# A change to a kernel

A Trainium2 kernel in raw Bass. Each change is traced through the code before it is run; then its result is given, and at the end why.

## The inputs

From the reference program:

~~~python
D_MODEL = 1024
BATCH = 1
SEQ = 1024
DEPTH = 1
HEAD_DIM = 64
SWA_Q_HEADS = 8
SWA_KV_HEADS = 2
SWA_GROUP = SWA_Q_HEADS // SWA_KV_HEADS
WINDOW = 128
SWA_BLOCK = 128
DIFF_HEADS = 4
DIFF_QBLOCK = 128
ROPE_THETA = 10000.0
N_EXPERTS = 32
TOP_K = 4
D_FF = D_MODEL
SWIGLU_LIMIT = 7.0
SWIGLU_ALPHA = 1.702
MOE_BLOCK = 128
RMS_EPS = 1e-5
SWA_Q_W = SWA_Q_HEADS * HEAD_DIM
SWA_KV_W = SWA_KV_HEADS * HEAD_DIM
DIFF_QK_W = DIFF_HEADS * 2 * HEAD_DIM
DIFF_V_W = DIFF_HEADS * 2 * HEAD_DIM
IN_SPLITS = (SWA_Q_W, SWA_KV_W, SWA_KV_W, DIFF_QK_W, DIFF_QK_W, DIFF_V_W, D_MODEL, D_MODEL)
IN_WIDTH = sum(IN_SPLITS)
kernel_name = "hybrid_swa_sink_diffattn_gated_moe"
_drawn_inputs = setup_inputs
def setup_inputs(seed: int = 0) -> dict:
    key = jax.random.key(seed)
    ks = jax.random.split(key, 22)
    n = lambda k, shape, s: jax.random.normal(k, shape, jnp.float32) * s
    L, D, E, F = DEPTH, D_MODEL, N_EXPERTS, D_FF
    return {
        "x": n(ks[0], (BATCH, SEQ, D), 1.0),
        "attn_norm_g": 1.0 + n(ks[1], (L, D), 0.01),
        "w_in": n(ks[2], (L, D, IN_WIDTH), D ** -0.5),
        "b_in": n(ks[3], (L, IN_WIDTH), 0.02),
        "swa_sinks": n(ks[4], (L, SWA_Q_HEADS), 0.5),
        "diff_lambda_q1": n(ks[5], (L, HEAD_DIM), 0.1),
        "diff_lambda_k1": n(ks[6], (L, HEAD_DIM), 0.1),
        "diff_lambda_q2": n(ks[7], (L, HEAD_DIM), 0.1),
        "diff_lambda_k2": n(ks[8], (L, HEAD_DIM), 0.1),
        "diff_subln_g": 1.0 + n(ks[9], (L, 2 * HEAD_DIM), 0.01),
        "w_swa_out": n(ks[10], (L, SWA_Q_W, D), SWA_Q_W ** -0.5),
        "w_diff_out": n(ks[11], (L, DIFF_V_W, D), DIFF_V_W ** -0.5),
        "w_o": n(ks[12], (L, D, D), D ** -0.5),
        "ffn_norm_g": 1.0 + n(ks[13], (L, D), 0.01),
        "router_w": n(ks[14], (L, D, E), D ** -0.5),
        "router_b": n(ks[15], (L, E), 0.01),
        "w1": n(ks[16], (L, E, D, 2 * F), D ** -0.5),
        "b1": n(ks[17], (L, E, 2 * F), 0.01),
        "w2": n(ks[18], (L, E, F, D), F ** -0.5),
        "b2": n(ks[19], (L, E, D), 0.01),
        "final_norm_g": 1.0 + n(ks[20], (D,), 0.01),
    }
def setup_inputs(seed=0):
    import zlib
    import numpy as np
    out = dict(_drawn_inputs(seed))
    spreads = {}
    factors = {'swa_sinks': 7.391,
     'diff_lambda_q1': 29.08,
     'diff_subln_g': 7.894,
     'b1': 8.0,
     'b2': 46.537,
     'final_norm_g': 200.0,
     'ffn_norm_g': 2.922,
     'router_b': 8.872}
    for name, (base, spread) in spreads.items():
        noise = np.random.default_rng([zlib.crc32(name.encode()), seed]).standard_normal(out[name].shape)
        drawn = base * np.exp(spread * noise) if base else spread * noise
        out[name] = __import__('jax').numpy.asarray(drawn.astype(out[name].dtype))
    for name, factor in factors.items():
        out[name] = (out[name] * factor).astype(out[name].dtype)
    return out
~~~

## The kernel

This version passes the check below. Parts that the changes do not touch are left out, as marked.

~~~python
import numpy as np
from contextlib import ExitStack
import concourse.bass as bass
from concourse import mybir
F32 = mybir.dt.float32
BF16 = mybir.dt.bfloat16
I32 = mybir.dt.int32
U32 = mybir.dt.uint32
ALU = mybir.AluOpType
ACT = mybir.ActivationFunctionType
AX = mybir.AxisListType
P = 128
D = 1024
S = 1024
NT = S // P
KD = D // P
# ... lines 17 to 19 left out
NEXP, TOPK = 32, 4
FF = 1024
EPS = 1e-5
ATT_SCALE = HD ** -0.5
# ... lines 24 to 35 left out
    before = np.where(k > q, 0.0, NEG).astype(np.float32)
# ... lines 37 to 45 left out
def keys_of(unit):
    kind, i, _ = unit
    if kind == "diff":
        return list(range(i + 1))
    return [i - 1, i] if i else [0]
def program(nc, a, debug=None):
    with ExitStack() as kept:
# ... lines 53 to 61 stand in the diff
    ctx = ExitStack()
    with ctx:
        def sb(name, shape, dt=F32):
            return ctx.enter_context(nc.sbuf_tensor(name, shape, dt))
        def sem(name):
            return ctx.enter_context(nc.semaphore(name))
        pair = [ctx.enter_context(nc.psum_tensor(f"pair{i}", [P, 1024], F32)) for i in range(2)]
        bank = [pair[i // 2][:, 512 * (i % 2):512 * (i % 2 + 1)] for i in range(4)]
        bank += [ctx.enter_context(nc.psum_tensor(f"bank{i}", [P, 512], F32))[:, :] for i in range(4, 8)]
        ident, causal, band = tabs_s[:, 0:P], tabs_s[:, 2 * P:3 * P], tabs_s[:, P:3 * P]
# ... lines 72 to 90 left out
        reg_p = reg_r[:, 0:8192]
        reg_w = reg_r[:, 8192:16384]
        reg_kv = reg_r[:, 16384:]
        reg_g = sb("reg_g", [P, 2048])
        hT = reg_h[:, :].rearrange("p (k n) -> p k n", k=KD)
        x2 = reg_h[:, :].rearrange("p (t n) -> p t n", t=NT)
# ... lines 97 to 119 left out
        early_in, late_in = sem("early_in"), sem("late_in")
        x_in = [sem("x_in0"), sem("x_in1")]
        rms_ready = sem("rms_ready")
        h_ready = sem("h_ready")
        h_turned = sem("h_turned")
        hT_act, hT_dve = sem("hT_act"), sem("hT_dve")
        w_in_s = [sem("w_in0"), sem("w_in1")]
        proj_done, proj_taken = sem("proj_done"), sem("proj_taken")
        rope_ready, rope_turned, qk_stored = sem("rope_ready"), sem("rope_turned"), sem("qk_stored")
        lam_dot, lam_exp = sem("lam_dot"), sem("lam_exp")
        score_ready, max_ready, exp_ready = sem("score_ready"), sem("max_ready"), sem("exp_ready")
        mix_ready, p_turned = sem("mix_ready"), sem("p_turned")
        pT_act, pT_dve = sem("pT_act"), sem("pT_dve")
        pv_ready, o_taken = sem("pv_ready"), sem("o_taken")
        subln_rms, subln_done = sem("subln_rms"), sem("subln_done")
        o_turned, oaT_ready, obT_ready = sem("o_turned"), sem("oaT_ready"), sem("obT_ready")
# ... lines 136 to 142 stand in the diff
        NPROJ = len(CHUNKS) * NT
        block = ctx.enter_context(nc.Block())
        @block.sync
        def _(sp):
            sp.dma_start(tabs_s[:, :], tabs_d).then_inc(early_in, 16)
            sp.dma_start(g1_b, a["attn_norm_g"][0].partition_broadcast(P)).then_inc(early_in, 16)
# ... lines 149 to 167 left out
            with nc.allow_non_contiguous_dma(reason="2048 gate biases, one for a partition"):
# ... lines 169 to 188 left out
            sp.dma_start(w_sd[:, 1, :, :], a["w_diff_out"][0].rearrange("(j p) n -> p j n", p=P)).then_inc(wsd_in, 16)
            for g in range(2, 4):
                load_gate(g)
            sp.dma_start(wo_s, a["w_o"][0].rearrange("(k p) n -> p k n", p=P)).then_inc(wo_in, 16)
            for g in range(4, 2 * KD):
# ... lines 194 to 200 stand in the diff
                act.wait_ge(x_in[t % 2], 16 * (t // 2 + 1))
                act.activation(junk, xin[t % 2], ACT.Square, accum_out=ss1[:, t:t + 1])
                act.drain()
                act.activation(rms1[:, t:t + 1], ss1[:, t:t + 1], ACT.Sqrt, bias=eps_c, scale=1.0 / D).then_inc(rms_ready, 1)
            def store_h(t):
                act.wait_ge(h_turned, 2 * t + 1)
                act.activation(hT[:, 0:4, t * P:(t + 1) * P], bank[4 + 2 * (t % 2)][:, :].rearrange("p (k n) -> p k n", k=4),
                               ACT.Copy).then_inc(hT_act, 1)
            act.wait_ge(lam_dot, 1)
            def store_qk(n):
# ... lines 211 to 214 left out
                if c == 1:
                    act.activation(kaT[:, blk], b[:, 0:P], ACT.Copy).then_inc(qk_stored, 1)
                else:
                    dst = {0: qaT, 2: qbT, 3: kbT}[c]
                    act.activation(dst[:, :, blk], b[:, :].rearrange("p (j n) -> p j n", j=4), ACT.Copy).then_inc(qk_stored, 1)
            for t in range(NT + 1):
                if t < NT:
                    norm_rms(t)
# ... lines 223 to 229 left out
            act.activation(lam_e, lam_s, ACT.Exp).then_inc(lam_exp, 1)
            def exps(u):
                kind, i, j = UNITS[u]
                n = len(keys_of(UNITS[u])) * P
                for c in range(2):
# ... lines 235 to 238 left out
                    act.activation(probs[u % 2][c][:, 0:n], pair[c][:, 0:n], ACT.Exp, bias=nm[:, s:s + 1],
                                   scale=ATT_SCALE, accum_out=lsum[:, s:s + 1]).then_inc(exp_ready, 1)
                    if kind == "swa":
                        head = j + 4 * c
                        act.activation(sink_e[:, s:s + 1], sinks[:, head:head + 1], ACT.Exp, bias=nm[:, s:s + 1]).then_inc(exp_ready, 1)
            def store_p(u):
# ... lines 245 to 250 left out
                act.activation(pT[u % 2][:, 0:w], bank[4][:, 0:w], ACT.Copy).then_inc(pT_act, 1)
# ... lines 252 to 258 left out
            act.activation(rmsb, ssb, ACT.Sqrt, bias=eps_c, scale=1.0 / (2 * HD)).then_inc(subln_rms, 1)
            for i in range(NT):
                act.wait_ge(o_turned, 2 * i + 1)
                act.activation(qaT[:, :, i * P:(i + 1) * P], bank[2 * (i % 2)][:, :].rearrange("p (j n) -> p j n", j=4),
                               ACT.Copy).then_inc(oaT_ready, 1)
            for s in range(4 * KD):
# ... lines 265 to 268 left out
                act.activation(sg[(s // 2) % 2][br], bank[br][:, :], ACT.Sigmoid,
                               bias=gate_bias[:, 8 * br + d:8 * br + d + 1]).then_inc(gate_sig, 1)
        @block.vector
        def _(dve):
            dve.memset(eps_c, EPS).then_inc(lam_dot, 1)
            def norm(t):
# ... lines 275 to 279 left out
                dve.scalar_tensor_tensor(out=hn[t % 2], in0=xin[t % 2], scalar=rstd1[:, t:t + 1], in1=g1_b,
                                         op0=ALU.mult, op1=ALU.mult).then_inc(h_ready, 1)
# ... lines 282 to 285 left out
            def bias_and_rope(n):
# ... lines 287 to 304 left out
                for h in range(2):
                    dve.tensor_tensor(rv[:, :, h, :], xv[:, :, 1 - h, :],
                                      sv[:, h, :].unsqueeze(1).to_broadcast([P, heads, HD // 2]), ALU.mult)
                dve.drain()
                dve.tensor_tensor(x[:, 0:w].rearrange("p (h e) -> p h e", h=heads), x[:, 0:w].rearrange("p (h e) -> p h e", h=heads),
                                  cos_s[:, t, :].unsqueeze(1).to_broadcast([P, heads, HD]), ALU.mult)
# ... lines 311 to 330 left out
            for n in range(2):
                dve.tensor_tensor_reduce(junk_o[:, n * HD:(n + 1) * HD], lamv[:, 2 * n * HD:(2 * n + 1) * HD],
                                         lamv[:, (2 * n + 1) * HD:(2 * n + 2) * HD], 1.0, 0.0, ALU.mult, ALU.add,
                                         lam_s[:, n:n + 1]).then_inc(lam_dot, 1)
            dve.tensor_scalar(neg_sinks, sinks, -1.0, None, ALU.mult)
            dve.tensor_scalar(subln[:, :], subln[:, :], 1.0 - LAM_INIT, None, ALU.mult)
# ... lines 337 to 340 left out
            def maxima(u):
                kind, i, j = UNITS[u]
                keys = keys_of(UNITS[u])
                for c in range(2):
# ... lines 345 to 353 left out
                    if kind == "swa":
                        head = j + 4 * c
                        dve.tensor_scalar(nm[:, s:s + 1], mx[:, s:s + 1], -ATT_SCALE, neg_sinks[:, head:head + 1],
                                          ALU.mult, ALU.min).then_inc(max_ready, 1)
                    elif n > masked:
                        dve.tensor_scalar(nm[:, s:s + 1], mx[:, s:s + 1], coef[:, c:c + 1], -ATT_SCALE, ALU.max, ALU.mult).then_inc(max_ready, 1)
                    else:
                        dve.tensor_scalar(nm[:, s:s + 1], mx[:, s:s + 1], -ATT_SCALE, None, ALU.mult).then_inc(max_ready, 1)
            def exp_count(u):
                return 2 * u + 2 * units_before("swa", u)
            def mix(u):
# ... lines 365 to 376 left out
                dve.scalar_tensor_tensor(out=coef[:, 0:1], in0=lsum[:, s:s + 1], scalar=neg_lam, in1=r[:, 1:2],
                                         op0=ALU.mult, op1=ALU.mult)
                dve.drain()
                pr = probs[u % 2]
                dve.scalar_tensor_tensor(out=pr[0][:, 0:n], in0=pr[1][:, 0:n], scalar=coef[:, 0:1], in1=pr[0][:, 0:n],
                                         op0=ALU.mult, op1=ALU.add).then_inc(mix_ready, 1)
# ... lines 383 to 391 left out
            def finish(u):
# ... lines 393 to 396 left out
                if kind == "swa":
                    for c in range(2):
                        ins = dve.tensor_scalar(oan[:, i, j, c * HD:(c + 1) * HD], o[:, c * HD:(c + 1) * HD], r[:, c:c + 1], None, ALU.mult)
                    ins.then_inc(o_taken, 1)
                else:
                    dve.tensor_scalar(obn[:, i, j, :], o[:, 0:P], r[:, 0:1], None, ALU.mult)
                    dve.drain()
                    dve.tensor_tensor_reduce(junk_o, obn[:, i, j, :], obn[:, i, j, :], 1.0, 0.0, ALU.mult, ALU.add,
# ... lines 405 to 417 left out
            for i in range(NT):
                o = obn[:, i, :, :]
                dve.tensor_tensor(o, o, rstdb[:, 4 * i:4 * i + 4].unsqueeze(2).to_broadcast([P, 4, P]), ALU.mult)
                dve.drain()
                dve.tensor_tensor(o, o, subln[:, :].unsqueeze(1).to_broadcast([P, 4, P]), ALU.mult).then_inc(subln_done, 1)
# ... lines 423 to 430 left out
            for m in range(2 * KD):
                d, half = m // 2, m % 2
                for br in range(2):
# ... lines 434 to 436 left out
                    ins = dve.tensor_tensor(g, g, bank[2 + br + 2 * (m % 2)], ALU.mult)
# ... lines 438 to 440 left out
        def _(pe):
# ... lines 442 to 499 left out
            def turn_p(u):
# ... lines 501 to 515 left out
                if ins is None:
                    pe.drain()
                    pe.sem_inc(p_turned, 1)
# ... lines 519 to 582 left out
                        pe.wait_ge(mix_done, m - 1)
                    oT = (qaT, qbT)[br]
                    for j in range(4):
                        ins = pe.matmul(bank[2 + br + 2 * (m % 2)], w_sd[:, br, j, d * P:(d + 1) * P], oT[:, j, tok],
                                        start=(j == 0), stop=(j == 3))
                    ins.then_inc(y_ready, 1)
# ... lines 589 to 595 stand in the diff
ROWS = S + CAP
PIECES = 4
PC = FF // PIECES
SWIGLU_LIMIT, SWIGLU_ALPHA = 7.0, 1.702
def expert_constants():
    p = np.arange(P)
    f = np.zeros((P, 640), np.float32)
    f[:, 0:CAP] = np.arange(CAP)[None, :]
    f[:, 384:387] = S + p[:, None] + P * np.arange(CT)[None, :]
    f[:CANDS, 387] = CAP * (1 + p[:CANDS] // NEXP)
# ... lines 606 to 609 left out
    b = np.zeros((P, 256 + 8 * 6 + 1), np.float32)
    b[:, 0:128] = (p[:, None] < p[None, :])
    b[:, 128:256] = 1.0
    g = b[:, 256:304].reshape(P, 8, 6)
    g[:, :, 0] = np.arange(8)[None, :]
    g[:, :, 1] = p[:, None]
# ... lines 616 to 622 stand in the diff
    ident = tabs_s[:, 0:P]
    xn_d = nc.dram_tensor("xn_rows", [ROWS, D], F32, kind="Internal").ap()
    acc_d = nc.dram_tensor("acc_rows", [ROWS, D], F32, kind="Internal").ap()
    with ExitStack() as ctx:
        def sb(name, shape, dt=F32):
            return ctx.enter_context(nc.sbuf_tensor(name, shape, dt))
        def sem(name):
            return ctx.enter_context(nc.semaphore(name))
        bank = [ctx.enter_context(nc.psum_tensor(f"xbank{i}", [P, 512], F32)) for i in range(8)]
        x2 = reg_h[:, :].rearrange("p (t n) -> p t n", t=NT)
        w1r = reg_r[:, 0:16384].rearrange("p (q k h c) -> p q k h c", q=PIECES, k=KD, h=2)
        w2r = reg_r[:, 16384:].rearrange("p (q k c) -> p q k c", q=PIECES, k=KD)
        mixT = reg_r[:, 8192:16384].rearrange("p (k n) -> p k n", k=KD)
        wo_s = reg_r[:, 16384:].rearrange("p (k n) -> p k n", k=KD)
        xg = sb("xg", [P, CT, D])
        xT = sb("xT", [P, KD, CAP])
        actT = sb("actT", [P, KD, CAP])
        yT = sb("yT", [P, KD, CAP])
        yrow = sb("yrow", [P, CT, D])
# ... lines 642 to 650 left out
        onehot = sb("onehot", [P, NT, CAP], BF16)
        at = 0
        gl = [reg_h[:, at + n * CAP:at + (n + 1) * CAP] for n in range(2)]
        ul = [reg_h[:, at + (2 + n) * CAP:at + (3 + n) * CAP] for n in range(2)]
        sg = [reg_h[:, at + (4 + n) * CAP:at + (5 + n) * CAP] for n in range(2)]
        xgf, xTf, actf, yTf, yrf = (v[:, :, :].rearrange("p a b -> p (a b)") for v in (xg, xT, actT, yT, yrow))
# ... lines 657 to 668 left out
        hot = yrf[:, 512:640].rearrange("p (k e) -> p k e", k=TOPK)
# ... lines 670 to 676 left out
        iota_s = fcs[:, 0:CAP]
# ... lines 678 to 682 left out
        gcur = bcs[:, 256:304].rearrange("p (t v) -> p t v", t=NT)
# ... lines 684 to 686 left out
        top = sm[:, 32:96].rearrange("p (t k) -> p t k", t=NT)
        topi = sm[:, 96:160].bitcast(U32).rearrange("p (t k) -> p t k", t=NT)
        topf = sm[:, 160:192].rearrange("p (t k) -> p t k", t=NT)
        ex = sm[:, 192:224].rearrange("p (t k) -> p t k", t=NT)
        ntop, exs, rexs = sm[:, 224:232], sm[:, 232:240], sm[:, 240:248]
# ... lines 692 to 697 left out
        idxs, gates_s = sm[:, 336:339].bitcast(I32), sm[:, 340:343]
        ss3, rms3, rstd3 = sm[:, 352:360], sm[:, 360:368], sm[:, 368:376]
        spare = sm[0:1, 384:400]
        route_in, xn_out, acc_out, zero_out = sem("route_in"), [sem("xn_out0"), sem("xn_out1")], sem("acc_out"), sem("zero_out")
        setup, order_in = sem("setup"), sem("order_in")
        rms2_ready, xn_ready, xn_turned, xnT_act, xnT_dve = (sem(n) for n in ("rms2_ready", "xn_ready", "xn_turned", "xnT_act", "xnT_dve"))
        logits_done, logits_taken, top_ready, ex_ready, mask_ready = (sem(n) for n in ("logits_done", "logits_taken", "top_ready", "ex_ready", "mask_ready"))
        count_done, flag_ready, pos_done, cand_ready, list_done, list_ready = (
            sem(n) for n in ("count_done", "flag_ready", "pos_done", "cand_ready", "list_done", "list_ready"))
        gt_done, gt_taken, b2_done, acc_ready = (sem(n) for n in ("gt_done", "gt_taken", "b2_done", "acc_ready"))
        b1_turned, b1_taken = sem("b1_turned"), sem("b1_taken")
        w1_in = [sem(f"w1_in{q}") for q in range(PIECES)]
        w2_in = [sem(f"w2_in{q}") for q in range(PIECES)]
        o_proj, x2_done = sem("o_proj"), sem("x2_done")
        hot_ready, slots_done, slots_ready = sem("hot_ready"), sem("slots_done"), sem("slots_ready")
        rows_in, waits_taken = sem("rows_in"), sem("waits_taken")
        x_turned, xT_act, xT_dve = sem("x_turned"), sem("xT_act"), sem("xT_dve")
        up_done, up_taken, gate_ready, sig_ready, act_ready = (sem(n) for n in ("up_done", "up_taken", "gate_min", "sig_ready", "act_ready"))
        down_done, down_taken = sem("down_done"), sem("down_taken")
        y_turned, yrow_act, yrow_dve, sslots_ready, rows_added = (
            sem(n) for n in ("y_turned", "yrow_act", "yrow_dve", "sslots_ready", "rows_added"))
        f_g = sem("f_g")
        f_in, f_rms, f_ready, f_out = [sem(f"f_in{t}") for t in range(NT)], sem("f_rms"), sem("f_ready"), sem("f_out")
        fin = [v[:, n * D:(n + 1) * D] for v in (xgf, xTf, actf) for n in range(3)][:NT]
        fin_g, fin_junk = yTf[:, 0:D], yrf[:, 0:D]
        def by_slots(eng, count, body):
# ... lines 724 to 732 left out
            choose(VARIANTS)
# ... lines 734 to 741 left out
        def item(eng, what, i):
            return eng.value_load(listi[0:1, what, bass.ds(i, 1)], min_val=0, max_val=(NEXP - 1, CAP)[what])
# ... lines 744 to 749 left out
        block = ctx.enter_context(nc.Block())
# ... lines 751 to 799 left out
        def _(pool):
# ... lines 801 to 805 left out
            def gather(i_next, n):
                def rows(tiles):
                    pool.wait_ge(slots_ready, i_next + 1)
                    if not (isinstance(i_next, int) and i_next == 0):
                        pool.wait_ge(x_turned, CT * 2 * i_next)
# ... lines 811 to 817 left out
            def scatter(i, n):
                def rows(tiles):
                    pool.wait_ge(sslots_ready, i + 1)
                    pool.wait_ge(yrow_act, CT * (i + 1) + 1)
                    pool.wait_ge(yrow_dve, CT * (i + 1) + 1)
                    take_waits(2 * i + 3)
                    for m in range(tiles):
                        pool.indirect_dma_start(out=acc_d, out_offset=bass.IndirectOffsetOnAxis(ap=idxs[:, m:m + 1].bitcast(U32), axis=0),
                                                in_=yrow[:, m, :], in_offset=None, compute_op=ALU.add).then_inc(rows_added, 16)
# ... lines 827 to 837 left out
            with pool.Fori(0, EXTRA) as i:
                with pool.If(i < n_items):
                    n_now, n_next = item(pool, 1, i), item(pool, 1, i + 2)
                    gather(i + 2, n_next)
                    scatter(i, n_now)
        @block.scalar
        def _(act):
            act.wait_ge(setup, 1)
            def norm_rms(t):
                act.wait_ge(x2_done, 2 * (t + 1))
                act.activation(junk, x2[:, t, :], ACT.Square, accum_out=ss2[:, t:t + 1])
                act.drain()
                act.activation(rms2[:, t:t + 1], ss2[:, t:t + 1], ACT.Sqrt, bias=eps_c, scale=1.0 / D).then_inc(rms2_ready, 1)
            def store_xn(t):
                act.wait_ge(xn_turned, 2 * t + 1)
# ... lines 853 to 866 stand in the diff
            act.activation(gT[:, 0:512], bank[4][0:NEXP, :], ACT.Copy)
            act.activation(gT[:, 512:1024], bank[5][0:NEXP, :], ACT.Copy).then_inc(gt_taken, 1)
            def turn_x(i_next, n):
# ... lines 870 to 878 stand in the diff
                    for f in range(KD):
                        act.wait_ge(gate_ready, i * KD + (f + 1))
                        act.activation(sg[f % 2][:, 0:nv], gl[f % 2][:, 0:nv], ACT.Sigmoid, scale=SWIGLU_ALPHA).then_inc(sig_ready, 1)
                by_slots(act, n, body)
            def store_y(i, n):
                def body(nv):
                    for d in range(KD):
                        act.wait_ge(down_done, i * KD + (d + 1))
                        act.activation(yT[:, d, 0:nv], bank[4 + d % 2][:, 0:nv], ACT.Copy).then_inc(down_taken, 1)
                by_slots(act, n, body)
            def weigh_y(i, n):
                def tiles(nt):
# ... lines 891 to 899 stand in the diff
            turn_x(0, item(act, 1, 0))
            with act.Fori(0, EXTRA) as i:
                with act.If(i < n_items):
                    n_now, n_next = item(act, 1, i), item(act, 1, i + 1)
                    sigmoids(i, n_now)
                    turn_x(i + 1, n_next)
                    store_y(i, n_now)
                    weigh_y(i, n_now)
            for t in range(NT):
                act.wait_ge(f_in[t], 16)
                act.activation(fin_junk, fin[t], ACT.Square, accum_out=ss3[:, t:t + 1])
                act.drain()
                act.activation(rms3[:, t:t + 1], ss3[:, t:t + 1], ACT.Sqrt, bias=eps_c, scale=1.0 / D).then_inc(f_rms, 1)
        @block.vector
        def _(dve):
            dve.memset(eps_c, EPS).then_inc(setup, 1)
            dve.memset(zero, 0.0).then_inc(setup, 1)
# ... lines 917 to 922 stand in the diff
                    dve.tensor_tensor(v, v, bank[2 + half][:, :], ALU.add).then_inc(x2_done, 1)
            def norm(t):
                dve.wait_ge(rms2_ready, t + 1)
                dve.reciprocal(rstd2[:, t:t + 1], rms2[:, t:t + 1])
                dve.drain()
# ... lines 928 to 930 left out
                dve.scalar_tensor_tensor(out=xn[t % 2], in0=x2[:, t, :], scalar=rstd2[:, t:t + 1], in1=g2_b,
                                         op0=ALU.mult, op1=ALU.mult).then_inc(xn_ready, 1)
            def store_xn(t):
                dve.wait_ge(xn_turned, 2 * t + 2)
                if t >= 2:
                    dve.wait_ge(logits_done, t - 1)
                dve.tensor_copy(xnT[t % 2][:, 4:8, :], bank[5 + 2 * (t % 2)][:, :].rearrange("p (k n) -> p k n", k=4)).then_inc(xnT_dve, 1)
            def best(t):
# ... lines 939 to 941 left out
                dve.max(top[:, t, :], lg[:, t, :])
                dve.drain()
                dve.max_index(topi[:, t, :], top[:, t, :], lg[:, t, :])
                dve.tensor_scalar(ntop[:, t:t + 1], top[:, t, 0:1], -1.0, None, ALU.mult)
                dve.drain()
                dve.tensor_copy(topf[:, t, :], topi[:, t, 0:TOPK]).then_inc(top_ready, 1)
            def gate(t):
                dve.wait_ge(ex_ready, t + 1)
                dve.reciprocal(rexs[:, t:t + 1], exs[:, t:t + 1])
                dve.drain()
                dve.tensor_scalar(ex[:, t, :], ex[:, t, :], rexs[:, t:t + 1], None, ALU.mult)
                for k in range(TOPK):
                    dve.tensor_scalar(hot[:, k, :], iota_e, topf[:, t, k:k + 1], None, ALU.is_equal)
                dve.drain()
                dve.tensor_tensor(maskf[:, t, :], hot[:, 0, :], hot[:, 1, :], ALU.add)
                dve.tensor_scalar(gates[:, t, :], hot[:, 0, :], ex[:, t, 0:1], None, ALU.mult)
                for k in range(1, TOPK):
                    dve.drain()
                    if k >= 2:
                        dve.tensor_tensor(maskf[:, t, :], maskf[:, t, :], hot[:, k, :], ALU.add)
                    dve.scalar_tensor_tensor(out=gates[:, t, :], in0=hot[:, k, :], scalar=ex[:, t, k:k + 1], in1=gates[:, t, :],
                                             op0=ALU.mult, op1=ALU.add)
# ... lines 964 to 980 stand in the diff
            dve.tensor_tensor(gres, gv, gparts[:, :, :, 0], ALU.subtract)
            dve.drain()
            dve.tensor_copy(gparts[:, :, :, 1], gres)
            dve.drain()
            dve.tensor_tensor(gres2, gres, gparts[:, :, :, 1], ALU.subtract)
# ... lines 986 to 991 left out
            dve.tensor_tensor(rv, rv, maskf, ALU.mult)
# ... lines 993 to 997 left out
            dve.tensor_scalar(lists[:, 1, 0:NEXP], bank[2][:, 256:256 + NEXP], float(CAP), None, ALU.min)
# ... lines 999 to 1001 left out
            dve.tensor_scalar(cand_v[0:CANDS, 0, :], ones_f[0:CANDS, :], cand_exp, None, ALU.mult)
            dve.tensor_scalar(cand_v[0:CANDS, 2, :], ones_f[0:CANDS, :], cand_first, None, ALU.mult)
            dve.tensor_scalar(cand_n, cand_n, cand_first, float(CAP), ALU.subtract, ALU.min)
            dve.drain()
            dve.tensor_scalar(cand_v[0:CANDS, 1, :], ones_f[0:CANDS, :], cand_n, None, ALU.mult).then_inc(flag_ready, 1)
# ... lines 1007 to 1010 left out
            dve.tensor_scalar(cand_hot[0:CANDS, :], iota_e[0:CANDS, 0:NLIST - NEXP], cand_pos, cand_flag, ALU.is_equal, ALU.mult).then_inc(cand_ready, 1)
# ... lines 1012 to 1015 left out
            def slots(i_next, cond=None):
                e = item(dve, 0, i_next)
                dve.tensor_copy(rk0, rankm[:, bass.ds(e, 1), :].rearrange("p o t -> p (o t)"))
                dve.tensor_copy(basec, lists[:, 2, bass.ds(i_next, 1)])
                dve.tensor_copy(gcur[:, :, 3:6], gparts[:, bass.ds(e, 1), :, :].rearrange("p o t v -> p (o t) v"))
                dve.drain()
                dve.tensor_scalar(rk, rk0, basec, None, ALU.subtract)
                dve.drain()
                for t in range(NT):
                    ins = dve.tensor_scalar(onehot[:, t, :], iota_s, rk[:, t:t + 1], None, ALU.is_equal)
# ... lines 1026 to 1032 stand in the diff
                dve.drain()
                dve.tensor_tensor(padf, padf, unused_row, ALU.mult)
                dve.tensor_tensor(idxf, idxf, v[:, :, 1], ALU.add)
                dve.tensor_tensor(gateg, gateg, v[:, :, 4], ALU.add)
                dve.drain()
                dve.tensor_tensor(gateg, gateg, v[:, :, 5], ALU.add)
                dve.tensor_tensor(idxf, idxf, padf, ALU.add)
                dve.drain()
                if not (isinstance(i_next, int) and i_next == 0):
                    dve.wait_ge(rows_in, 16 * CT * i_next)
                dve.tensor_copy(idxg, idxf).then_inc(slots_ready, 1)
            def turn_x(i_next, n):
# ... lines 1045 to 1053 stand in the diff
                    for f in range(KD):
                        b = 2 * (f % 2)
                        g, u, s = gl[f % 2][:, 0:nv], ul[f % 2][:, 0:nv], sg[f % 2][:, 0:nv]
                        dve.wait_ge(up_done, i * KD + (f + 1))
                        dve.tensor_scalar(g, bank[b][:, 0:nv], b1c[:, f:f + 1], SWIGLU_LIMIT, ALU.add, ALU.min).then_inc(gate_ready, 1)
                        dve.tensor_scalar(u, bank[b + 1][:, 0:nv], b1c[:, KD + f:KD + f + 1], SWIGLU_LIMIT, ALU.add, ALU.min).then_inc(up_taken, 1)
# ... lines 1060 to 1062 left out
                        dve.wait_ge(sig_ready, i * KD + (f + 1))
                        dve.tensor_tensor(u, u, g, ALU.mult)
                        dve.drain()
                        dve.tensor_tensor(actT[:, f, 0:nv], u, s, ALU.mult).then_inc(act_ready, 1)
                by_slots(dve, n, body)
            def weigh_y(i, n):
# ... lines 1069 to 1077 stand in the diff
                dve.tensor_copy(b1c, b1T[:, bass.ds(e, 1), :].rearrange("p o f -> p (o f)"))
                dve.drain()
            def pass_on():
                dve.tensor_copy(idxa, idxg)
                dve.tensor_copy(gatea, gateg)
                dve.drain()
            def keep_slots(i):
                dve.wait_ge(rows_added, 16 * CT * i + 16)
                dve.tensor_copy(idxs, idxa)
                dve.tensor_copy(gates_s, gatea).then_inc(sslots_ready, 1)
                dve.drain()
            n_items = items(dve)
            dve.sem_inc(yrow_dve, 1)
            slots(0)
# ... lines 1092 to 1097 left out
            turn_x(0, item(dve, 1, 0))
            dve.wait_ge(zero_out, 32 * CT)
            dve.memset(yT[:, :, :], 0.0)
            pass_on()
            slots(1)
            read_slots(1)
            dve.wait_ge(b1_taken, 1)
            bias(0)
            dve.wait_ge(acc_out, 16 * NT)
# ... lines 1107 to 1119 stand in the diff
                dve.wait_ge(f_rms, t + 1)
                dve.reciprocal(rstd3[:, t:t + 1], rms3[:, t:t + 1])
                dve.drain()
                dve.scalar_tensor_tensor(out=fin[t], in0=fin[t], scalar=rstd3[:, t:t + 1], in1=fin_g,
                                         op0=ALU.mult, op1=ALU.mult).then_inc(f_ready, 1)
        @block.tensor
        def _(pe):
# ... lines 1127 to 1180 left out
            w = NLIST - NEXP
            for v in range(3):
                ins = pe.matmul(bank[1][:, v * w:(v + 1) * w], cand_v[0:CANDS, v, :], cand_hot[0:CANDS, :], start=True, stop=True)
            ins.then_inc(list_done, 1)
            def slots(i_next):
# ... lines 1186 to 1192 stand in the diff
                pe.wait_ge(rows_in, (i_next + 1) * 16 * CT)
                def tiles(nt):
                    for m in range(nt):
                        if m == 1 and not isinstance(i_next, int):
                            pe.wait_ge(up_taken, i_next * KD - 1)
                        if m == 2:
                            pe.wait_ge(xT_act, i_next * CT + 1)
                            pe.wait_ge(xT_dve, i_next * CT + 1)
# ... lines 1201 to 1215 stand in the diff
                        if c == 0:
                            pe.wait_ge(w1_in[q], (i + 1) * 32)
                        b = 2 * (f % 2)
                        if f >= 2:
                            pe.wait_ge(up_taken, i * KD + (f - 1))
                        for h in range(2):
                            for k in range(KD):
                                ins = pe.matmul(bank[b + h][:, 0:nv], w1r[:, q, k, h, c:c + P], xT[:, k, 0:nv], start=(k == 0), stop=(k == KD - 1))
                        ins.then_inc(up_done, 1)
# ... lines 1225 to 1230 stand in the diff
                        if c == 0:
                            pe.wait_ge(w2_in[q], (i + 1) * 16)
                        if d >= 2:
                            pe.wait_ge(down_taken, i * KD + (d - 1))
                        for k in range(KD):
                            ins = pe.matmul(bank[4 + d % 2][:, 0:nv], w2r[:, q, k, c:c + P], actT[:, k, 0:nv], start=(k == 0), stop=(k == KD - 1))
                        ins.then_inc(down_done, 1)
                by_slots(pe, n, body)
            def turn_y(i, n):
                pe.wait_ge(down_taken, (i + 1) * KD)
                def tiles(nt):
                    for m in range(nt):
                        if m == 2:
                            pe.wait_ge(yrow_act, i * CT + 2)
                            pe.wait_ge(yrow_dve, i * CT + 2)
# ... lines 1246 to 1255 stand in the diff
            pe.wait_ge(gt_taken, 1)
            for n in range(2 * NT):
                t, half = n // 2, n % 2
                if n >= 2:
                    pe.wait_ge(acc_ready, n - 1)
                pe.matmul(bank[6 + n % 2][:, :], gT[:, t * P:(t + 1) * P], b2n[:, half * 512:(half + 1) * 512],
                          start=True, stop=True).then_inc(b2_done, 1)
# ... lines 1263 to 1269 stand in the diff
            pe.reg_load(reg_next, listi[0:1, 1, 1:2])
# ... lines 1271 to 1284 stand in the diff
_INS = ["x", "attn_norm_g", "w_in", "b_in", "swa_sinks", "diff_lambda_q1", "diff_lambda_k1", "diff_lambda_q2", "diff_lambda_k2",
        "diff_subln_g", "w_swa_out", "w_diff_out", "w_o", "ffn_norm_g", "router_w", "router_b", "w1", "b1", "w2", "b2", "final_norm_g"]
def kernel(**inputs):
    import concourse.bacc as bacc
    from concourse.bass_utils import run_bass_kernel_spmd
# ... lines 1290 to 1299 left out
~~~

## The check

Each version is built for the chip and then run in the instruction-level simulator with its race detector on. The run must end, and the outputs must be finite and agree with the reference within bounds. A version can fail by a data race, a semaphore race, a deadlock, NaN or inf, wrong values, a read of memory that it has not written, or a refusal by the build. The simulator fills memory that was never written with NaN and refuses most reads of bytes that still belong to an earlier tile.

## Change 1, to the kernel above

~~~diff
--- before.py
+++ after.py
@@ -53,9 +53,10 @@
         tabs_s = kept.enter_context(nc.sbuf_tensor("tabs_s", [P, 3 * P], F32))
         reg_h = kept.enter_context(nc.sbuf_tensor("reg_h", [P, 8192], F32))
         reg_r = kept.enter_context(nc.sbuf_tensor("reg_r", [P, 3 * 8192], F32))
-        attention_half(nc, a, tabs_s, reg_h, reg_r)
-        expert_half(nc, a, tabs_s, reg_h, reg_r)
-def attention_half(nc, a, tabs_s, reg_h, reg_r):
+        x_back = kept.enter_context(nc.semaphore("x_back"))
+        attention_half(nc, a, tabs_s, reg_h, reg_r, x_back)
+        expert_half(nc, a, tabs_s, reg_h, reg_r, x_back)
+def attention_half(nc, a, tabs_s, reg_h, reg_r, x_back):
     tabs, rope = shape_constants()
     tabs_d = nc.inline_tensor(tabs, name="masks_table").ap()
     rope_d = nc.inline_tensor(rope, name="rope_table").ap()
@@ -136,7 +137,6 @@
         wsd_in, wo_in = sem("wsd_in"), sem("wo_in")
         gw_in = [sem(f"gw_in{i}") for i in range(4)]
         gate_ready, gate_sig, y_ready, mix_done = sem("gate_ready"), sem("gate_sig"), sem("y_ready"), sem("mix_done")
-        x_back = sem("x_back")
         x_d = a["x"][0].rearrange("(t p) n -> t p n", p=P)
         w_in_d = a["w_in"][0].rearrange("(k p) n -> p k n", p=P)
         N_EARLY, N_LATE = 4 * 16, 10 * 16
@@ -194,7 +194,6 @@
                 load_gate(g)
             sp.wait_ge(gate_ready, 4 * KD)
             sp.dma_start(x2, a["x"][0].rearrange("(t p) n -> p t n", p=P)).then_inc(x_back, 16)
-            sp.wait_ge(x_back, 16)
         @block.scalar
         def _(act):
             def norm_rms(t):
@@ -589,7 +588,7 @@
             pe.wait_ge(wo_in, 16)
 CAP = 384
 CT = CAP // P
-VARIANTS = list(range(96, CAP + 1, 32))
+VARIANTS = [96] + list(range(128, CAP + 1, 16))
 EXTRA = NEXP + (S * TOPK) // (CAP + 1)
 NLIST = 48
 CANDS = 2 * NEXP
@@ -616,7 +615,7 @@
     g[:, :, 2] = 1.0
     b[:, 304] = 1.0
     return f, b
-def expert_half(nc, a, tabs_s, reg_h, reg_r):
+def expert_half(nc, a, tabs_s, reg_h, reg_r, x_back):
     fc, bc = expert_constants()
     fc_d = nc.inline_tensor(fc, name="slot_table").ap()
     bc_d = nc.inline_tensor(bc, name="order_table").ap()
@@ -853,14 +852,15 @@
                 if t >= 2:
                     act.wait_ge(logits_done, t - 1)
                 act.activation(xnT[t % 2][:, 0:4, :], bank[4 + 2 * (t % 2)][:, :].rearrange("p (k n) -> p k n", k=4), ACT.Copy).then_inc(xnT_act, 1)
-            for t in range(NT):
-                norm_rms(t)
-                if t >= 1:
+            for t in range(NT + 4):
+                if t >= 4:
+                    act.wait_ge(top_ready, t - 3)
+                    act.activation(ex[:, t - 4, :], top[:, t - 4, 0:TOPK], ACT.Exp, bias=ntop[:, t - 4:t - 3],
+                                   accum_out=exs[:, t - 4:t - 3]).then_inc(ex_ready, 1)
+                if t < NT:
+                    norm_rms(t)
+                if 1 <= t <= NT:
                     store_xn(t - 1)
-            store_xn(NT - 1)
-            for t in range(NT):
-                act.wait_ge(top_ready, t + 1)
-                act.activation(ex[:, t, :], top[:, t, 0:TOPK], ACT.Exp, bias=ntop[:, t:t + 1], accum_out=exs[:, t:t + 1]).then_inc(ex_ready, 1)
             act.wait_ge(b1_turned, 1)
             act.activation(b1T[:, :, :].rearrange("p e f -> p f e"), bank[3][:, :].rearrange("p (f e) -> p f e", f=2 * KD), ACT.Copy).then_inc(b1_taken, 1)
             act.wait_ge(gt_done, 1)
@@ -870,9 +870,7 @@
                 def tiles(nt):
                     for m in range(nt):
                         act.wait_ge(x_turned, i_next * 2 * CT + (2 * m + 1))
-                        act.activation(xT[:, 0:4, m * P:(m + 1) * P], bank[(6, 0, 6)[m]][:, :].rearrange("p (k n) -> p k n", k=4), ACT.Copy).then_inc(xT_act, 1)
-                    if nt < CT:
-                        act.sem_inc(xT_act, CT - nt)
+                        act.activation(xT[:, 0:4, m * P:(m + 1) * P], bank[(6, 0, 6)[m]][:, :].rearrange("p (k n) -> p k n", k=4), ACT.Copy).then_inc(xT_act, 1 + (CT - nt) * (m == nt - 1))
                 by_tiles(act, n, tiles)
             def sigmoids(i, n):
                 def body(nv):
@@ -891,9 +889,7 @@
                     act.wait_ge(sslots_ready, i + 1)
                     for m in range(nt):
                         act.wait_ge(y_turned, i * 2 * CT + (2 * m + 1))
-                        act.activation(yrow[:, m, 0:512], bank[(6, 4, 6)[m]][:, :], ACT.Copy, scale=gates_s[:, m:m + 1]).then_inc(yrow_act, 1)
-                    if nt < CT:
-                        act.sem_inc(yrow_act, CT - nt)
+                        act.activation(yrow[:, m, 0:512], bank[(6, 4, 6)[m]][:, :], ACT.Copy, scale=gates_s[:, m:m + 1]).then_inc(yrow_act, 1 + (CT - nt) * (m == nt - 1))
                 by_tiles(act, n, tiles)
             n_items = items(act)
             act.sem_inc(yrow_act, 1)
@@ -917,6 +913,8 @@
             dve.wait_ge(route_in, 6 * 16)
             dve.wait_ge(order_in, 16)
             def residual(t):
+                if t == 0:
+                    dve.wait_ge(x_back, 16)
                 for half in range(2):
                     v = x2[:, t, half * 512:(half + 1) * 512]
                     dve.wait_ge(o_proj, 2 * t + half + 1)
@@ -964,17 +962,17 @@
                 dve.drain()
                 dve.tensor_copy(maskb[:, t, 0:NEXP], maskf[:, t, :])
                 dve.tensor_copy(maskb[:, t, NEXP:CANDS], maskf[:, t, :]).then_inc(mask_ready, 1)
-            for t in range(NT + 3):
-                if t < NT:
-                    residual(t)
+            for t in range(NT + 4):
                 if 1 <= t <= NT:
                     norm(t - 1)
                 if 2 <= t <= NT + 1:
                     store_xn(t - 2)
-                if t >= 3:
+                if 3 <= t <= NT + 2:
                     best(t - 3)
-            for t in range(NT):
-                gate(t)
+                if t >= 4:
+                    gate(t - 4)
+                if t < NT:
+                    residual(t)
             gv = gates.rearrange("p t e -> p e t")
             dve.tensor_copy(gparts[:, :, :, 0], gv)
             dve.drain()
@@ -1026,7 +1024,7 @@
                 ins.then_inc(hot_ready, 1)
             def read_slots(i_next):
                 dve.wait_ge(slots_done, i_next + 1)
-                v = bank[0][:, 0:CT * 6].rearrange("p (m v) -> p m v", m=CT)
+                v = bank[5][:, 0:CT * 6].rearrange("p (m v) -> p m v", m=CT)
                 dve.tensor_scalar(padf, v[:, :, 2], -1.0, 1.0, ALU.mult, ALU.add)
                 dve.tensor_scalar(idxf, v[:, :, 0], float(P), None, ALU.mult)
                 dve.tensor_copy(gateg, v[:, :, 3])
@@ -1045,9 +1043,7 @@
                 def tiles(nt):
                     for m in range(nt):
                         dve.wait_ge(x_turned, i_next * 2 * CT + (2 * m + 2))
-                        dve.tensor_copy(xT[:, 4:8, m * P:(m + 1) * P], bank[(7, 1, 7)[m]][:, :].rearrange("p (k n) -> p k n", k=4)).then_inc(xT_dve, 1)
-                    if nt < CT:
-                        dve.sem_inc(xT_dve, CT - nt)
+                        dve.tensor_copy(xT[:, 4:8, m * P:(m + 1) * P], bank[(7, 1, 7)[m]][:, :].rearrange("p (k n) -> p k n", k=4)).then_inc(xT_dve, 1 + (CT - nt) * (m == nt - 1))
                 by_tiles(dve, n, tiles)
             def swiglu(i, n):
                 def body(nv):
@@ -1069,9 +1065,7 @@
                 def tiles(nt):
                     for m in range(nt):
                         dve.wait_ge(y_turned, i * 2 * CT + (2 * m + 2))
-                        dve.tensor_scalar(yrow[:, m, 512:1024], bank[(7, 5, 7)[m]][:, :], gates_s[:, m:m + 1], None, ALU.mult).then_inc(yrow_dve, 1)
-                    if nt < CT:
-                        dve.sem_inc(yrow_dve, CT - nt)
+                        dve.tensor_scalar(yrow[:, m, 512:1024], bank[(7, 5, 7)[m]][:, :], gates_s[:, m:m + 1], None, ALU.mult).then_inc(yrow_dve, 1 + (CT - nt) * (m == nt - 1))
                 by_tiles(dve, n, tiles)
             def bias(j):
                 e = item(dve, 0, j)
@@ -1107,13 +1101,13 @@
             with dve.Fori(0, EXTRA) as i:
                 with dve.If(i < n_items):
                     n_now, n_next = item(dve, 1, i), item(dve, 1, i + 1)
+                    slots(i + 2)
                     swiglu(i, n_now)
-                    turn_x(i + 1, n_next)
-                    slots(i + 2)
-                    bias(i + 1)
                     keep_slots(i)
                     pass_on()
                     read_slots(i + 2)
+                    turn_x(i + 1, n_next)
+                    bias(i + 1)
                     weigh_y(i, n_now)
             dve.wait_ge(f_g, 16)
             for t in range(NT):
@@ -1186,7 +1180,7 @@
                 pe.wait_ge(hot_ready, i_next + 1)
                 for m in range(CT):
                     for t in range(NT):
-                        ins = pe.matmul(bank[0][:, m * 6:(m + 1) * 6], onehot[:, t, m * P:(m + 1) * P], gcur[:, t, :],
+                        ins = pe.matmul(bank[5][:, m * 6:(m + 1) * 6], onehot[:, t, m * P:(m + 1) * P], gcur[:, t, :],
                                         start=(t == 0), stop=(t == NT - 1))
                 ins.then_inc(slots_done, 1)
             def turn_x(i_next, n):
@@ -1201,15 +1195,11 @@
                         for k in range(KD):
                             ins = pe.transpose(bank[(6, 0, 6)[m] + k // 4][:, (k % 4) * P:(k % 4 + 1) * P], xg[:, m, k * P:(k + 1) * P], ident)
                             if k % 4 == 3:
-                                ins.then_inc(x_turned, 1)
-                    if nt < CT:
-                        pe.drain()
-                        pe.sem_inc(x_turned, 2 * (CT - nt))
+                                ins.then_inc(x_turned, 1 + 2 * (CT - nt) * (m == nt - 1 and k == KD - 1))
                 by_tiles(pe, n, tiles)
             def up(i, n):
                 pe.wait_ge(xT_act, (i + 1) * CT)
                 pe.wait_ge(xT_dve, (i + 1) * CT)
-                pe.wait_ge(slots_ready, i + 2)
                 def body(nv):
                     for f in range(KD):
                         q, c = divmod(f * P, PC)
@@ -1225,6 +1215,7 @@
                 by_slots(pe, n, body)
             def down(i, n):
                 def body(nv):
+                    pe.wait_ge(slots_ready, i + 3)
                     pe.wait_ge(act_ready, (i + 1) * KD)
                     for d in range(KD):
                         q, c = divmod(d * P, PC)
@@ -1246,10 +1237,7 @@
                         for k in range(KD):
                             ins = pe.transpose(bank[(6, 4, 6)[m] + k // 4][:, (k % 4) * P:(k % 4 + 1) * P], yT[:, k, m * P:(m + 1) * P], ident)
                             if k % 4 == 3:
-                                ins.then_inc(y_turned, 1)
-                    if nt < CT:
-                        pe.drain()
-                        pe.sem_inc(y_turned, 2 * (CT - nt))
+                                ins.then_inc(y_turned, 1 + 2 * (CT - nt) * (m == nt - 1 and k == KD - 1))
                 by_tiles(pe, n, tiles)
             n_items = items(pe)
             slots(0)
@@ -1263,7 +1251,6 @@
             pe.wait_ge(acc_ready, 2 * NT)
             pe.wait_ge(slots_ready, 1)
             turn_x(0, item(pe, 1, 0))
-            pe.wait_ge(xT_act, CT)
             slots(1)
             reg_now, reg_next, reg_after = (pe.alloc_register(n) for n in ("tokens_now", "tokens_next", "tokens_after"))
             pe.reg_load(reg_now, listi[0:1, 1, 0:1])
@@ -1271,14 +1258,13 @@
             with pe.Fori(0, EXTRA) as i:
                 with pe.If(i < n_items):
                     n_now, n_next = pe.snap(reg_now), pe.snap(reg_next)
+                    up(i, n_now)
                     pe.reg_load(reg_after, listi[0:1, 1, bass.ds(i + 2, 1)])
-                    up(i, n_now)
                     pe.wait_ge(yrow_act, i * CT + 1)
                     pe.wait_ge(yrow_dve, i * CT + 1)
+                    slots(i + 2)
                     turn_x(i + 1, n_next)
                     down(i, n_now)
-                    pe.wait_ge(xT_act, (i + 2) * CT)
-                    slots(i + 2)
                     turn_y(i, n_now)
                     pe.reg_mov(reg_now, reg_next)
                     pe.reg_mov(reg_next, reg_after)
~~~

### Trace

1. Hunks in diff order.
- `x_back` becomes a semaphore kept over both halves; SP's final wait on it goes, and `residual(0)` gains it.
- `VARIANTS` goes to 96, 128, 144, ..., 384.
- ACT merges the `ex` exponentials into the norm loop, four tiles behind.
- ACT/DVE/PE tile loops put the missing counts on the last instruction (`xT_act`, `yrow_act`, `xT_dve`, `yrow_dve`, `x_turned`, `y_turned`); two `pe.drain()` go.
- DVE merges `gate` into the tile loop and moves `residual` to its end.
- The slot result moves from `bank[0]` to `bank[5]` (PE `slots`, DVE `read_slots`).
- DVE's loop becomes slots, swiglu, keep, pass, read, turn_x, bias, weigh.
- PE: `up` loses its `slots_ready` wait, `down` gains `slots_ready, i + 3`, `slots(i + 2)` moves before `turn_x`, and two `xT_act` waits go.

2. `x_back`. The DMA writes `x2` in `reg_h`, which is kept. It is issued after `sp.wait_ge(gate_ready, 4 * KD)` as before. The first reader in the second half is `residual(0)`, now behind `dve.wait_ge(x_back, 16)`. The full 16 means that all data landed (the Trainium skill, DMA page). ACT's `norm_rms` reads behind `x2_done`. Closed.

3. Router loop: is there a cycle? In trip t=4 DVE runs norm(3), store_xn(2), best(1), gate(0), residual(4). ACT runs ex(0), norm_rms(4), store_xn(3). `gate(0)` needs `ex_ready` 1; ACT's ex(0) needs `top_ready` 1, which best(0) gave in DVE trip 3. ACT's trip 3 ends with store_xn(2), which needs norm(2), also DVE trip 3. `norm_rms(4)` needs residual(4), after gate(0), whose exponential ACT has already done. In trips 8 to 11 ACT still gives ex(4..7) before gate(4..7). ACT and DVE close no cycle. PE's order in this phase is left out.

4. Merged increments. With nt=1, `x_turned` gets 1 at k=3 and 1+4 at k=7, total 6 = 2·CT. ACT waits for base+1 and DVE for base+2; both are met only after their half. With nt=3 the extra is 0. `xT_act` with nt=2 gets 1 then 2, total 3. Matmuls complete in program order (the Trainium skill, TensorE page), so the last transpose's increment covers the earlier ones without the drain. Closed.

5. `VARIANTS`. All widths are at most 384, so a bank's 512 columns hold them. `yT` is cleared once, so columns past nv are finite. How `choose` picks is left out.

6. DVE slot data. `slots(i+2)` rewrites `onehot` and `gcur`, which PE's slots(i+1) read; `read_slots(i+1)` waited for `slots_done` i+2 before that. `keep_slots(i)` copies idxa (item i), `pass_on` moves idxg (i+1), and `read_slots(i+2)` rewrites idxg after `rows_in` 16·CT·(i+2). The rotation is intact.

7. Waiting cycle in the main loop, i=0. PE: up(0), slots(2), turn_x(1), down(0), turn_y(0). DVE: slots(2), swiglu(0), read_slots(2), turn_x(1), weigh_y(0). `down` waits for `slots_ready` 3, which read_slots(2) gives after PE's slots(2). Both come earlier on their queues. No cycle appears.

8. `bank[5]` in the loop. PE's slots(i+2) writes it; the last earlier reader is DVE's weigh_y(i-1) at m=1. `pe.wait_ge(yrow_dve, i * CT + 1)` equals the initial 1 plus CT·i, so all of weigh_y(i-1) is done. `down(i)` writes it at odd d after `slots_ready` i+3, given at the end of read_slots(i+2). At i=0, slots(2) follows read_slots(1) through `hot_ready` 3. These close.

9. `bank[5]` before the loop. ACT reads it in `act.activation(gT[:, 512:1024], bank[5][0:NEXP, :], ACT.Copy).then_inc(gt_taken, 1)`. PE now writes columns 0 to 17 of it in slots(0), and `pe.wait_ge(gt_taken, 1)` stands after slots(0) in PE's order. slots(0) itself waits for `hot_ready` 1, from DVE's slots(0), and no printed DVE line before that waits for `gt_taken`. No printed line orders ACT's read before PE's write. The transposes that fill the bank and some list waits are left out, so an unseen line could close this one; it stays a strong suspicion.

10. Banks 6 and 7 after the removed wait. In trip i, PE's `turn_x(i + 1)` transposes m=0 into banks 6 and 7. ACT reads bank 6 into `xT[:, 0:4]`; DVE reads bank 7 into `xT[:, 4:8]`. Then `turn_y(i)` writes m=0 into banks 6 and 7 (`bank[(6, 4, 6)[m] + k // 4]`). What orders those reads before it?
- ACT, bank 6: turn_y waits for `down_taken` (i+1)·KD, which ACT's `store_y(i)` gives after its own turn_x(i+1). ACT's queue is strict FIFO, so bank 6 is ordered.
- DVE, bank 7: the old text had PE's slots(i+2) between down and turn_y, waiting for `hot_ready` i+3, which DVE gave in slots(i+2), after turn_x(i+1). That wait ordered bank 7.

11. The new order at i=0. DVE gives `hot_ready` 3 at the head of the trip, `act_ready` up to 8 in swiglu(0), and `slots_ready` 3 in read_slots(2). Only then does it run turn_x(1), raising `xT_dve` from 3 to 6. PE before turn_y(0) waits for `yrow_dve` 1 (the initial increment), `hot_ready` 3, `slots_ready` 3, `act_ready` 8 and `down_taken`. None is raised by or after DVE's turn_x(1). ACT's store_y and turn_x wait on PE's `down_done` and `x_turned`, not on DVE's copies.

12. Could waits inside the tile loops close it? `pe.wait_ge(xT_dve, i_next * CT + 1)` is under `if m == 2`, so it runs only for three tiles and covers only the m=0 copy; the m=2 copy of bank 7 stays open. In turn_y, `yrow_dve` is waited for only at m=2, after m=0 has written bank 7. The next wait on the full `xT_dve` is in up(i+1), after turn_y(i). So with one, two or three tiles DVE's last bank 7 copy is unordered against PE's write to bank 7. Usually `down`'s matmuls give DVE time, but issue order on PE is no order for DVE. The PSUM page warns that PE write against a VectorE read of one bank raises a collision, unarbitrated.

13. Banks 0 and 1. turn_x(i+1) at m=1 waits for `up_taken` (i+1)·KD-1, covering f=6. up(i+1) waits for the full `xT_act` and `xT_dve`. Ordered.

14. Weighing. Bank 7 between DVE's turn_x(i+1) and PE's turn_y(i) is unordered on the printed lines in the first loop trip already; bank 5 against the `gT` copy may be met even earlier. Both are races over PSUM. Values, if timing holds, would be right, so the race detector is the likely place of failure. The forecast is a data race.

Verdict before the run: it fails with a data race (chance of passing: 8 in 100).

### Result

The version failed with a data race.

~~~text
PsumBankConflict: PSUM bank conflict (core 0): PE WRITE(xbank5) and the earlier Activation READ(xbank5) both use PSUM bank 5, partitions 0-31, and nothing orders them: the earlier instruction is Activation instruction #389 and engine PE is only synchronized with Activation instructions through #386.
Prior Instruction I-5664 : ACT Activation out=[dt.float32@yT_set+1536:[[3072, 32], [1, 512]]] in=[dt.float32@xbank5_set:[[512, 32], [1, 512]], 0, 1, 0] func=ActivationFunctionType.Copy  update:S[gt_taken]++1
Current Instruction I-10334 :  PE Matmult wait:S[hot_ready]>=1 out=[dt.float32@xbank5_set:[[512, 128], [1, 6]]] in=[dt.bfloat16@bcs_set+256:[[305, 128], [1, 6]], dt.bfloat16@onehot_set:[[3072, 128], [1, 128]]] start_tensor_calc=True stop_tensor_calc=False tile_size=(128, 128) tile_position=(0, 0) 
~~~

## Trying a fix

Step 9 found this: PE's `slots(0)` matmul I-10334 writes `xbank5` behind only `hot_ready` 1, while ACT's I-5664 read it and raises `gt_taken` afterwards. The wait belongs before `slots(0)`. Step 12's bank 7 gap is also mended, by a full `xT_dve` wait in `turn_y`.

~~~diff
--- before.py
+++ after.py
@@ -1230,4 +1230,5 @@
             def turn_y(i, n):
                 pe.wait_ge(down_taken, (i + 1) * KD)
+                pe.wait_ge(xT_dve, (i + 2) * CT)
                 def tiles(nt):
                     for m in range(nt):
@@ -1241,6 +1242,6 @@
                 by_tiles(pe, n, tiles)
             n_items = items(pe)
+            pe.wait_ge(gt_taken, 1)
             slots(0)
-            pe.wait_ge(gt_taken, 1)
             for n in range(2 * NT):
                 t, half = n // 2, n % 2
~~~

`gt_taken` 1 now orders ACT's bank 5 read before PE's first slot matmul, and `xT_dve` (i+2)·CT orders DVE's bank 7 reads before `turn_y`. DVE can reach that count after PE's `turn_x(i + 1)` without needing `turn_y(i)`, so no cycle appears. The remaining risk lies in the other reordered uses, whose left-out waits may hide another race. Chance of passing: 81 in 100.

The patched version passed the check.

The run confirms that the two waits leave no reported race and no deadlock; a chip run was not made. The patch cures the `bank[5]` fault. The bank 7 wait rests on the printed lines, as no run tested it alone. It gives up overlap: `slots(0)` now waits for ACT's copies, and `turn_y` holds its bank 6 transposes too, though only those with `k // 4` equal to 1 at m=0 need it.

## Why change 1 failed

The deciding rule is the PSUM page's in the Trainium skill: guard by bank and quadrant. Before the change the slot matmuls wrote `bank[0]`, so the late wait harmed nothing; it guarded the `b2n` matmuls, which read `gT`. By that page, a TensorE write and a ScalarE read at once raise `PSUM_COLLISION` with wrong data. A chip is exposed whenever the timing allows; not run.

The trace in hindsight. The forecast of a data race was right, and step 9 decided it; its doubt about unseen lines is settled by the message.

Step 8's "the last earlier reader is DVE's weigh_y(i-1) at m=1" is false for a one-tile item, which has no m=1. There the last of these readers is ACT's `store_y` at d=7, `bank[4 + d % 2]`, ordered by `down_taken` in `turn_y`.

Step 11's list of PE waits omits, among others, `rows_in`, `w1_in` and `w2_in`, whose senders are largely left out. The second fault, DVE's bank 7 copy against `turn_y`, is therefore likely, and was not reported. The patched version does not have it: `pe.wait_ge(xT_dve, (i + 2) * CT)` now stands ahead of the transposes in `turn_y`.

To carry over. When a change moves a matmul result to another PSUM bank, list every earlier read or write of the new bank by another engine, set-up code before the loop included, and check that each is ordered before the first new write, and not just by a wait somewhere later on the writing engine's queue.
